# A change to a kernel

A Trainium2 kernel in raw Bass. Each change is traced through the code before it is run; then its result is given, and at the end why.

## The inputs

From the reference program:

~~~python
D_MODEL = 1024
BATCH = 1
SEQ = 256
DEPTH = 2
HEAD_DIM = 64
HEADS_PER_GROUP = 8
DILATION_GROUPS = ((128, 1), (512, 4), (2048, 16))
N_GROUPS = len(DILATION_GROUPS)
N_ATTN_HEADS = N_GROUPS * HEADS_PER_GROUP
QKV_WIDTH = N_ATTN_HEADS * HEAD_DIM
ATTN_OUT = HEADS_PER_GROUP * HEAD_DIM
CONV_WIDTH = D_MODEL
CONV_K = 3
D_FF = ((8 * D_MODEL // 3) + 127) // 128 * 128
IN_WIDTH = 3 * QKV_WIDTH + 3 * CONV_WIDTH + 2 * D_MODEL
NUM_BUCKETS = 32
MAX_DISTANCE = 2048
BLOCK = 128
N_SUB = 3
EPS = 1e-6
NEG_INF = -1e30
MLSTM_INNER = 2 * D_MODEL
MLSTM_HEADS = 4
MLSTM_HEAD_DIM = MLSTM_INNER // MLSTM_HEADS
MLSTM_CONV = 4
QKV_BLOCK = 4
MLSTM_CHUNK = 128
S5_GROUP = 16
S5_GROUPS = D_MODEL // S5_GROUP
S5_STATE = 64
S5_CHUNK = 128
DT_MIN = 0.001
DT_MAX = 0.1
D_FF_2 = 2816
N_EXPERTS = 8
TOP_K = 2
N_EVEN = (DEPTH + 1) // 2
N_ODD = DEPTH // 2
DEEPNORM_ALPHA = (2 * DEPTH) ** 0.25
DEEPNORM_BETA = (8 * DEPTH) ** -0.25
LN_EPS = 1e-5
_drawn_inputs = setup_inputs
def setup_inputs(seed=0):
    out = dict(first_inputs(seed))
    for name, value in second_inputs(seed + 1).items():
        if name != "x":
            out[name + "_2"] = value
    return out
def setup_inputs(seed=0):
    import zlib
    import numpy as np
    out = dict(_drawn_inputs(seed))
    spreads = {}
    factors = {'ada_b_2': 3.736,
     'ln_mix_g_2': 3.49,
     'ln_mix_b_2': 3.45,
     'ln_ffn_g_2': 3.708,
     'ln_ffn_b_2': 3.578,
     'mlstm_conv_b_2': 8.0,
     'mlstm_norm_w_2': 8.0,
     'mlstm_skip_2': 8.0,
     's5_lambda_re_2': 64.0,
     's5_lambda_im_2': 64.0,
     's5_b_re_2': 64.0,
     's5_b_im_2': 62.944,
     's5_c_re_2': 41.848,
     's5_c_im_2': 59.536,
     's5_log_dt_2': 60.096,
     's5_b_glu_2': 8.0}
    for name, (base, spread) in spreads.items():
        noise = np.random.default_rng([zlib.crc32(name.encode()), seed]).standard_normal(out[name].shape)
        drawn = base * np.exp(spread * noise) if base else spread * noise
        out[name] = __import__('jax').numpy.asarray(drawn.astype(out[name].dtype))
    for name, factor in factors.items():
        out[name] = (out[name] * factor).astype(out[name].dtype)
    return out
~~~

## The kernel

This version passes the check below. Parts that the changes do not touch are left out, as marked.

~~~python
from contextlib import ExitStack
import numpy as np
import concourse.bass as bass
from concourse import mybir
F32 = mybir.dt.float32
U32 = mybir.dt.uint32
I32 = mybir.dt.int32
ALU = mybir.AluOpType
ACT = mybir.ActivationFunctionType
AX = mybir.AxisListType.X
P = 128
D = 1024
S = 256
DEPTH = 2
DT = D // P
# ... lines 16 to 23 left out
QT = NG * HG * HD // P
VW = NG * HG * HD
MT = 16
# ... lines 27 to 44 left out
SLOTS = 3
# ... lines 46 to 49 left out
class Linear:
    def __init__(self, chunks, groups, width, source, adas=0, **also):
        self.chunks, self.groups, self.width, self.source = chunks, groups, width, source
        self.adas, self.also = adas, also
        self.full, self.free = [0] * LIN, [0] * LIN
        self.at = []
        for j in range(chunks):
            row = []
            for m in range(groups):
                b = (j * groups + m) % LIN
                row.append((b, self.full[b], self.free[b]))
                self.free[b] += 1
                if m < groups - 1:
                    self.full[b] += 1
            self.at.append(row)
            if j == SLOTS - 1:
                self.per_full, self.per_free = list(self.full), list(self.free)
        self.order = [(kind, n) for n in range(max(chunks, adas))
                      for kind, many in (("ada", adas), ("main", chunks)) if n < many]
        both = bool(chunks and adas)
        self.rounds = (min(chunks, adas) if both else max(chunks, adas)) // SLOTS
        self.step = 2 if both else 1
    def counts(self):
        c = {"chunk": self.chunks + self.adas, "of " + self.source: self.chunks, **self.also}
        for b in range(LIN):
            c[f"full{b}"] = self.full[b]
            c[f"free{b}"] = self.free[b]
        if self.adas:
            c["of ada"] = self.adas
        return c
class Rounds:
    def __init__(self, rounds, chunks, depth, source):
# ... lines 82 to 84 left out
        self.at, n = [], 0
        for groups in chunks:
# ... lines 87 to 94 left out
            self.at.append(row)
# ... lines 96 to 102 left out
class Sides:
    def __init__(self, edges, source):
        self.source, self.edges, self.parts = source, edges, len(edges) - 1
    def counts(self):
        return {"chunk": 2 * self.parts, "of " + self.source: 2, **{f"free{b}": 1 for b in range(LIN)}}
# ... lines 108 to 120 left out
def stages():
    up = lambda src, adas=0: Linear(11, 4, 32 * P, src, adas)
    down = lambda src: Linear(4, 2, 44 * P, src)
    norm = with_(uses(b5=1), squares=DT, most_squares=1, root=1, scaled=DT, h=DT)
    ln = with_(uses(b5=1, b6=1), mean=DT, squares=DT, root=1, h=DT)
    ln_after = with_(ln, most_x=1)
    ln_along = with_(ln, x_summed=DT)
    logits = with_(uses(b4=4, b5=4), maxima=1, probs=HG, bias_in=16)
    mix = uses(b4=4, b5=4, b6=1, b7=1)
# ... lines 130 to 136 stand in the diff
        "norm1": norm,
        "qk": Linear(6, 4, 32 * P, "w_qk", 6), "v": Linear(3, 4, 32 * P, "w_v"),
# ... lines 139 to 156 stand in the diff
        "gates": with_(uses(b4=1, b5=1), gate_logs=1, rows=1),
        "rows_t": with_(uses(b4=1, b5=1, b6=1), floor=1, decays=1),
        "scores": uses(b0=1, b1=1, b2=1, b3=1),
        "numer": with_(uses(b0=2, b1=2, b2=2, b3=2, b7=1), mvar=1, mroot=1, hn=1),
        "h_t": with_(uses(b0=2, b1=2, b2=2, b3=2), mh=1),
        "m_out": Linear(4, 2, 32 * P, "m_out"), "ln0": ln_after,
        "up3": up("up_3", 12), "down3": down("down_3"),
        "s5_b": {"s5_dt": 1, "s5_turns": 1, "s5_trig": 1, "s5_lags": 1, "s5_consts": 1, "s5_tables": 1, "s5_waves": 1},
# ... lines 165 to 168 left out
        "glu": Linear(4, 4, 32 * P, "glu"), "ln2": ln_along,
        "router": with_(uses(b4=2, b5=1), top=1, ratio=1, gate=1, picked=1),
# ... lines 171 to 179 left out
class Plan:
    def __init__(self):
        self.stage, self.base, self.period = {}, {}, {}
        total = {}
        for part, times in stages():
            start, run = dict(total), dict(total)
            for name, what in part.items():
                self.stage[name] = what
                self.base[name] = dict(run)
                for k, n in (what.counts() if not isinstance(what, dict) else what).items():
# ... lines 190 to 197 left out
class Place:
    def __init__(self, plan, name, rep=0):
        self.name, self.what, self.rep = name, plan.stage[name], rep
        self.base, self.period = plan.base[name], plan.period[name]
    def of(self, signal, k=0, i=0, per=0):
        n = self.base.get(signal, 0) + k
        for reg, step in ((self.rep, self.period.get(signal, 0)), (i, per)):
            if isinstance(reg, int):
# ... lines 206 to 209 left out
    def slot(self, pos, i=0, step=1):
        n = self.base.get("chunk", 0) + pos
        use = n // SLOTS
        for reg, per in ((self.rep, self.period["chunk"] // SLOTS), (i, step)):
            if isinstance(reg, int):
                use = use + reg * per
            elif per:
                use = reg * per + use
        return n % SLOTS, use
def walk(p, loop, main=None, ada=None):
    lin, do = p.what, {"main": main, "ada": ada}
    first = SLOTS * lin.step * lin.rounds
    if lin.rounds > 1:
        for i in loop(lin.rounds):
            for pos, (kind, n) in enumerate(lin.order[:SLOTS * lin.step]):
                if do[kind]:
                    do[kind](n, i, p.slot(pos, i, lin.step))
    else:
        first = 0
    for pos, (kind, n) in enumerate(lin.order):
        if pos >= first and do[kind]:
            do[kind](n, 0, p.slot(pos))
def loop_on(eng):
    def loop(times):
        with eng.Fori(0, times) as i:
            yield i
    return loop
def at(i, step, k):
    return i * step + k if not isinstance(i, int) else i * step + k
class Steps:
# ... lines 240 to 242 left out
    def one(self):
        self.n += 1
        return 1
    def count(self, but=0):
        n = self.n - but
        for reg, step in self.rounds:
            n = reg * step + n
        return n
    def loop(self, name, times):
        with self.eng.Fori(0, times) as i:
            start = self.n
            self.rounds.append((i, self.periods.get(name, 1)))
            yield i
            self.rounds.pop()
            self.periods[name] = self.n - start
        self.n = start + self.periods[name] * times
def vector_columns():
    cols, n = {}, 0
    for name, k in (("ada_b", DEPTH * 9 * DT), ("ada_b_2", DEPTH * 6 * DT),
# ... lines 262 to 268 left out
        cols[name] = n
        n += k
    return cols, n
VEC, VECS = vector_columns()
def build(nc, dram, out, periods):
    plan = Plan()
    with ExitStack() as ctx:
        sb = lambda name, shape, dt=F32: ctx.enter_context(nc.sbuf_tensor(name, shape, dt))
# ... lines 277 to 284 left out
        vec = sb("vec", [P, VECS])
        ident = sb("ident", [P, P])
        ones = sb("ones", [P, P])
        cond = sb("cond", [P, D])
        lvec = sb("lvec", [P, 6 * DT])
        mod = sb("mod", [P, 6 * DT])
        mod_next = sb("mod_next", [P, 6 * DT])
        ada_acc = sb("ada_acc", [P, 6 * DT])
        mod1 = sb("mod1", [P, 6 * DT])
        gain = sb("gain", [P, DT])
# ... lines 295 to 304 left out
        count = sb("count", [1, NE], I32)
# ... lines 306 to 309 left out
        vcol = lambda name, k=0, n=1: vec[:, VEC[name] + k:VEC[name] + k + n]
        mid, act2 = tiles(0, FT), tiles(FT, 2)
        qk = tiles(0, 2 * QT)
# ... lines 313 to 322 left out
        xm, zs, xc = tiles(0, MT), tiles(16, MT), tiles(32, MT)
# ... lines 324 to 382 left out
        dve_done = sem("dve_done")
        pool_done = sem("pool_done")
        block = ctx.enter_context(nc.Block())
        def place(name, rep=0):
            return Place(plan, name, rep)
# ... lines 388 to 391 left out
        def last_ada(p):
            return p.slot(p.what.order.index(("ada", p.what.adas - 1)))
        def group_end(p, j, m, i, where):
            if m == p.what.groups - 1:
                return chunk_done[where[0]], where[1] + 2
            b, k, _ = p.what.at[j][m]
            return bank_full[b], products(p, b, k, i, 0 if isinstance(i, int) else p.what.per_full[b])
        def round_end(p, c, m, i, after=0):
            n, b, k, _ = p.what.at[c][m]
            if m == len(p.what.at[c]) - 1:
                slot, use = p.slot(c, i)
                return chunk_done[slot], use + after + 2
            return bank_full[b], products(p, b, k + after * p.what.per_full[b], i, p.what.per_full[b])
# ... lines 405 to 408 left out
        def _(sp):
            for dst, src in ((x_tok, dram["x"]), (ident[:, :], dram["ident"]), (vec[:, :], dram["vec"]),
# ... lines 411 to 415 left out
            def stream(p):
                def load(source, width):
                    def chunk(n, i, where):
                        slot, use = where
                        src = dram[source][p.of("of " + source, n, i, SLOTS)]
                        sp.wait_ge(chunk_done[slot], use + 1)
                        sp.dma_start(ring[:, slot, 0:width], src).then_inc(chunk_in[slot], 16)
                    return chunk
                walk(p, loop_on(sp), load(p.what.source, p.what.width), load("ada", 32 * P))
            def stream_rounds(p):
                lin = p.what
                with sp.Fori(0, lin.rounds) as i:
                    src = dram[lin.source][p.of("of " + lin.source, 0, i, 1)]
                    for c, (lo, hi) in enumerate(zip(lin.edges, lin.edges[1:])):
                        slot, use = p.slot(c, i)
                        sp.wait_ge(chunk_done[slot], use + 1)
                        sp.dma_start(ring[:, slot, 0:hi - lo], src[:, lo:hi]).then_inc(chunk_in[slot], 16)
            def stream_sides(p):
                down = p.what
                for side in range(2):
                    src = dram[down.source][p.of("of " + down.source, side)]
                    for part, (lo, hi) in enumerate(zip(down.edges, down.edges[1:])):
                        slot, use = p.slot(side * down.parts + part)
                        sp.wait_ge(chunk_done[slot], use + 1)
                        sp.dma_start(ring[:, slot, 0:(hi - lo) * 512], src[:, lo * 512:hi * 512]).then_inc(chunk_in[slot], 16)
            for part, times in stages():
                names = [n for n in part if not isinstance(plan.stage[n], (dict, Made))]
# ... lines 443 to 460 left out
        def _(pe):
            loop = loop_on(pe)
            def chunk_landed(where):
                slot, use = where
                pe.wait_ge(chunk_in[slot], use * 16 + 16)
                return slot
            def close(ins, p, j, m, slot):
                b = p.what.at[j][m][0]
                if m == p.what.groups - 1:
# ... lines 470 to 472 left out
            def linear(p, moving, ready=None, after=None, reads_k=None):
                lin = p.what
                depth = lin.width // P // lin.groups
                def chunk(j, i, where):
                    slot = chunk_landed(where)
                    for m in range(lin.groups):
                        b, _, k_free = lin.at[j][m]
                        pe.wait_ge(bank_free[b], reads(p, b, k_free, i, 0 if isinstance(i, int) else lin.per_free[b]))
# ... lines 481 to 491 left out
                walk(p, loop, chunk)
            def norm(p):
# ... lines 494 to 498 left out
            def mean(p):
                pe.wait_ge(bank_free[5], reads(p, 5))
                if "most_x" in p.what:
# ... lines 502 to 522 left out
            def ffn(up, down, ready=None, after=None):
                linear(up, lambda k, n: h[:, k, :], ready)
                for b in range(LIN):
                    pe.wait_ge(bank_free[b], reads(down, b))
                linear(down, lambda k, n: mid[:, k, :], after=after)
            def v_product(p):
                for j in range(3):
                    slot = chunk_landed(p.slot(j))
                    for m in range(4):
                        b, _, k_free = p.what.at[j][m]
# ... lines 533 to 539 left out
            def logits(p, g):
                for n in range(HG):
                    b, off, f = 4 + n % 2, HD * (n % 2), g * HG // 2 + n // 2
                    q, k = qk[off:off + HD, f, :], qk[off:off + HD, QT + f, :]
# ... lines 544 to 599 left out
            with pe.Fori(0, DEPTH) as l:
                on = lambda name: place(name, l)
                norm(on("norm0"))
                ffn(on("up0"), on("down0"), on("norm0"))
                norm(on("norm1"))
                linear(on("qk"), lambda k, n: h[:, k, :], on("norm1"))
# ... lines 606 to 610 left out
                linear(on("cb"), lambda k, n: h[:, k, :])
                linear(on("gate_a"), lambda k, n: h[:, k, :])
# ... lines 613 to 622 left out
                linear(on("wo"), lambda k, n: merged[:, k, :])
                norm(on("norm2"))
                ffn(on("up2"), on("down2"), on("norm2"))
            norm(place("final_norm"))
            linear(place("xm"), lambda k, n: h[:, k, :], place("mod3"))
# ... lines 628 to 631 left out
            linear(place("vT"), lambda k, n: xm[:, n, :])
# ... lines 633 to 636 left out
            for t in range(TT):
                for b in range(LIN):
                    m = t * LIN + b
                    pe.wait_ge(bank_free[b], reads(p, b, t))
                    for n in range(4):
                        f = 4 * b + n
                        mm = pe.matmul(bank(b)[:, n * P:(n + 1) * P], xm[:, f, t * P:(t + 1) * P],
# ... lines 644 to 688 left out
            parts = lambda t: ((0, 0),) if t == 0 else ((P, 0), (S, 1))
            pe.wait_ge(bank_free[7], reads(p, 7))
            for n in range(MH):
                for t in range(TT):
                    for q, (c, s_t) in enumerate(parts(t)):
                        mm = pe.matmul(psum[:, 7 * 512 + t * MH + n:7 * 512 + t * MH + n + 1],
                                       score[:, n, c:c + P], ones[:, 0:1], start=(q == 0),
                                       stop=(q == len(parts(t)) - 1))
            mm.then_inc(signal["full7"], 1)
            for n in range(MH):
                for t in range(TT):
                    b, u = (2 * n + t) % LIN, (2 * n + t) // LIN
                    pe.wait_ge(bank_free[b], reads(p, b, u))
                    for q, (c, s_t) in enumerate(parts(t)):
                        mm = pe.matmul(bank(b), score[:, n, c:c + P], mv[:, s_t, n * 512:(n + 1) * 512],
                                       start=(q == 0), stop=(q == len(parts(t)) - 1))
# ... lines 705 to 717 left out
            linear(place("m_out"), lambda k, n: mh[:, k, :])
# ... lines 719 to 733 left out
            def kernels_out():
                p = place("s5_k")
                pe.wait_ge(signal["s5_lags"], place("s5_b").of("s5_lags", 1))
                for b in (4, 7):
# ... lines 738 to 748 left out
                    first = 4 if b == 7 else 0
                    pe.matmul(bank(b).rearrange("p (f c) -> p f c", f=4)[:, :, 0:32], ident[:, :],
                              skip[:, first:first + 4, :], start=False, stop=True).then_inc(bank_full[b], 1)
            ffn(place("up3"), place("down3"), place("ln0"), {2: kernels_out})
# ... lines 753 to 757 left out
            def states_in(q):
                b = 2 * (q % 2)
                pos = q // 2
                slot, use = place("s5_v").slot(1 + pos)
# ... lines 762 to 776 left out
            def lags_out():
                slot, use = place("s5_v").slot(0)
# ... lines 779 to 828 left out
            pe.wait_ge(signal["gate"], p.of("gate", 1))
# ... lines 830 to 843 left out
            def up_rounds(p, gp, width):
                lin = p.what
                columns = ((0, P // 2), (P // 2, P)) if width <= NARROW else ((0, P),)
                with pe.Fori(0, lin.rounds) as i:
                    for c, members in enumerate(lin.at):
                        slot = chunk_landed(p.slot(c, i))
                        for m, (n, b, _, k_free) in enumerate(members):
                            pe.wait_ge(bank_free[b], reads(p, b, k_free, i, lin.per_free[b]))
                            for k in range(lin.depth):
                                if c == 0 and m == 0:
                                    fb, use = gathered(k)
                                    pe.wait_ge(bank_free[fb], reads(gp, fb, use) + 1)
# ... lines 856 to 863 left out
            def expert(e, width):
# ... lines 865 to 875 left out
                for f in range(DT):
                    b, use = gathered(f)
                    pe.wait_ge(bank_free[b], reads(p, b, use))
# ... lines 879 to 884 left out
                down = p.what
                late = plan.stage["upE"].at[-1][-3:]
# ... lines 887 to 889 left out
                for side in range(2):
                    for part, (first, last) in enumerate(zip(down.edges, down.edges[1:])):
                        slot = chunk_landed(p.slot(side * down.parts + part))
                        if side == 0 and part == down.parts - 1:
                            for _, b, _, _ in late:
                                pe.wait_ge(bank_free[b], reads(p, b))
                        for n in reversed(range(lists)):
                            for k in range(first, last):
                                mm = pe.matmul(bank(2 * side + n)[0:slots(n), :],
                                               mid[:, k, n * P:n * P + slots(n)],
                                               ring[:, slot, (k - first) * 512:(k - first + 1) * 512],
# ... lines 901 to 915 left out
            with pe.Fori(0, NE) as e:
                many = pe.value_load(count[0:1, bass.ds(e, 1)], min_val=0, max_val=S)
# ... lines 918 to 933 left out
        def _(act):
            steps = Steps(act, periods["act"])
            def evacuate(p, mine, do):
                lin = p.what
                def chunk(j, i, where):
                    for m in mine:
                        b, _, k = lin.at[j][m]
                        act.wait_ge(*group_end(p, j, m, i, where))
                        do(j, m, i, half(b)).then_inc(bank_free[b], 1)
                walk(p, loop_on(act), chunk)
            def gated(p, func, buf, bias_col=None):
                lin = p.what
                def chunk(j, i, where):
                    for m in (0, 2):
                        b, _, k = lin.at[j][m]
                        act.wait_ge(*group_end(p, j, m, i, where))
                        act.wait_ge(bank_free[b + 1], reads(p, b + 1, k, i, 0 if isinstance(i, int) else lin.per_free[b]))
                        act.activation(buf[:, m // 2, :], half(b), func).then_inc(bank_free[b], 1)
                walk(p, loop_on(act), chunk)
# ... lines 953 to 955 left out
            def norm(p):
# ... lines 957 to 962 left out
                for k in range(DT):
                    act.wait_ge(signal["scaled"], p.of("scaled", k + 1))
                    act.activation(h[:, k, :], h[:, k, :], ACT.Identity, bias=mod[:, k:k + 1]).then_inc(signal["h"], 1)
# ... lines 966 to 990 left out
            act.wait_ge(signal["cond_in"], place("ada0").of("cond_in", 0))
            act.activation(cond[:, :], cond[:, :], ACT.Silu).then_inc(signal["cond_set"], 1)
            for b in range(LIN):
                act.wait_ge(bank_free[b], reads(place("norm0", 0), b))
            for l in steps.loop("layer", DEPTH):
                on = lambda name: place(name, l)
                norm(on("norm0"))
                gated(on("up0"), ACT.Silu, act2)
                norm(on("norm1"))
                evacuate(on("qk"), (0, 2), lambda j, m, i, ps:
                         act.activation(qk[:, at(i, 12, 4 * j + m), :], ps, ACT.Copy))
# ... lines 1002 to 1007 left out
                evacuate(on("gate_a"), range(4), lambda j, m, i, ps:
# ... lines 1009 to 1022 left out
                norm(on("norm2"))
                gated(on("up2"), ACT.Silu, act2)
            norm(place("final_norm"))
            evacuate(place("xm"), (0, 2), lambda j, m, i, ps:
                     act.activation(xm[:, at(i, 12, 4 * j + m), :], ps, ACT.Copy))
            evacuate(place("z"), range(4), lambda j, m, i, ps:
                     act.activation(zs[:, at(i, 12, 4 * j + m), :], ps, ACT.Silu))
            p = place("mconv")
            for f in range(MT):
                act.wait_ge(signal["conv"], p.of("conv", f + 1))
                e = act.activation(xc[:, f, :], xc[:, f, :], ACT.Silu, bias=vcol("mlstm_conv_b_2", f))
# ... lines 1034 to 1059 left out
            gated(place("up3"), ACT.Silu, act2)
# ... lines 1061 to 1063 left out
            act.activation(dt, vcol("s5_log_dt_2", 0, ST), ACT.Exp).then_inc(signal["s5_dt"], 1)
# ... lines 1065 to 1068 left out
            def kernels_in():
                p, kp = place("s5_v"), place("s5_k")
                slot, use = p.slot(0)
                act.wait_ge(chunk_done[slot], use + 1)
# ... lines 1073 to 1076 left out
                for b in (4, 7):
                    act.wait_ge(bank_full[b], products(kp, b))
                    first = 16 if b == 7 else 0
                    for j in range(SB):
                        for q in range(4):
                            e = act.activation(lags[32 * j:32 * j + 32, first + q:first + 16:4, 32 * j:P],
# ... lines 1083 to 1097 left out
            def inputs_in(g):
                p, b = place("s5_v"), 2 * (g % 2)
                slot, use = p.slot(1 + g // 4)
                if g % 4 == 0:
                    act.wait_ge(chunk_done[slot], use + 1)
# ... lines 1103 to 1133 left out
            for j in range(4):
                for m in (0, 2):
                    b, _, k = p.what.at[j][m]
# ... lines 1137 to 1139 left out
                    act.activation(val2[:, m // 2, :], half(b + 1), ACT.Sigmoid,
                                   bias=vcol("s5_b_glu_2", DT + f)).then_inc(bank_free[b + 1], 1)
# ... lines 1142 to 1149 left out
            for e in steps.loop("expert", NE):
# ... lines 1151 to 1156 left out
                lin = p.what
                with act.Fori(0, lin.rounds // 2) as i:
                    for c, members in enumerate(lin.at):
                        for m, (n, b, _, k) in enumerate(members):
                            act.wait_ge(*round_end(p, c, m, i))
                            act.activation(mid[:, at(i, lin.groups, n), :], half(b), ACT.Silu).then_inc(bank_free[b], 1)
                p = place("downE", e)
                for side in range(2):
                    slot, use = p.slot((side + 1) * p.what.parts - 1)
                    act.wait_ge(chunk_done[slot], use + 2)
# ... lines 1167 to 1175 left out
        def _(dve):
            steps = Steps(dve, periods["dve"])
            def loop(p):
                return lambda times: steps.loop(f"{p.name} chunks", times)
            def ada_sums(p):
                def chunk(n, i, where):
                    slot, use = where
                    dve.wait_ge(chunk_in[slot], use * 16 + 16)
                    for m in range(4):
                        c = 4 * n + m
                        col = ada_acc[:, c:c + 1] if isinstance(i, int) else ada_acc[:, bass.ds(i * 12 + c, 1)]
                        w = ring[:, slot, m * D:(m + 1) * D]
                        e = dve.scalar_tensor_tensor(w, w, 1.0, cond[:, :], ALU.mult, ALU.mult, accum_out=col)
                        if m < 3:
# ... lines 1190 to 1201 stand in the diff
                def chunk(j, i, where):
                    for m in mine:
                        dve.wait_ge(*group_end(p, j, m, i, where))
                        do(j, m, i, half(lin.at[j][m][0])).then_inc(bank_free[lin.at[j][m][0]], 1)
                walk(p, loop(p), chunk, sums)
            def gated(p, buf, dst, sums=None):
                lin = p.what
                def chunk(j, i, where):
                    for m in (1, 3):
                        b, _, k = lin.at[j][m]
                        dve.wait_ge(*group_end(p, j, m, i, where))
                        dve.wait_ge(bank_free[b - 1], reads(p, b - 1, lin.at[j][m - 1][2], i, 0 if isinstance(i, int) else lin.per_free[b - 1]) + 1)
                        o = dst[:, at(i, 6, 2 * j + m // 2), :]
                        dve.tensor_tensor(o, buf[:, m // 2, :], half(b), ALU.mult).then_inc(bank_free[b], 1)
                walk(p, loop(p), chunk, sums)
# ... lines 1217 to 1231 left out
            def add_to_x(p, scale, after):
                lin = p.what
                for j in range(lin.chunks):
                    for m in range(lin.groups):
                        f, b = j * lin.groups + m, lin.at[j][m][0]
                        if f > 1 and "most_squares" in after.what:
                            squares_so_far(after, f - 1)
                        elif f > 1:
                            for k in range(LIN):
                                dve.wait_ge(bank_free[k], reads(after, k) - 2 + (k < f) + (k + 4 < f))
                            x_so_far(after, f - 1)
                        dve.wait_ge(*group_end(p, j, m, 0, p.slot(j)))
                        dve.scalar_tensor_tensor(x[:, f, :], half(b), scale[:, f:f + 1], x[:, f, :],
                                                 ALU.mult, ALU.add).then_inc(bank_free[b], 1)
# ... lines 1246 to 1254 left out
            def norm(p, dst, gains):
# ... lines 1256 to 1258 left out
                                             ALU.mult, ALU.mult).then_inc(dve_done, steps.one())
                dve.wait_ge(dve_done, steps.count())
            def norm_mod(p):
                mean_square(p, 5, EPS)
                for k in range(DT):
                    dve.scalar_tensor_tensor(h[:, k, :], x[:, k, :], gain[:, k:k + 1], rms[:, :],
                                             ALU.mult, ALU.mult).then_inc(signal["scaled"], 1)
            def modulate(shift, scale):
# ... lines 1267 to 1281 stand in the diff
                    dve.wait_ge(bank_free[b], reads(p, b))
# ... lines 1283 to 1291 stand in the diff
                dve.wait_ge(bank_full[5], products(p, 5))
                dve.tensor_scalar(rms[:, :], half(5), 1.0 / D, None, ALU.mult).then_inc(bank_free[5], 1)
                dve.wait_ge(bank_free[5], reads(p, 5, 0) + 1)
                for k in range(DT):
                    dve.tensor_tensor(x[:, k, :], x[:, k, :], rms[:, :], ALU.subtract).then_inc(signal["mean"], 1)
                if meanwhile[1]:
                    meanwhile[1]()
                mean_square(p, 6, LN_EPS)
# ... lines 1300 to 1380 left out
            for b in range(LIN):
                dve.wait_ge(bank_full[b], products(p, b))
                dve.tensor_copy(x[:, 2 * b:2 * b + 2, :], bank(b)).then_inc(bank_free[b], 1)
            p = place("bias_rows")
            dve.wait_ge(bank_full[4], products(p, 4))
            dve.tensor_tensor(bias_row[:, 0:383], psum[0:NG * HG, 4 * 512:4 * 512 + 383], off_mask,
                              ALU.add).then_inc(bank_free[4], 1)
            dve.wait_ge(rows_out, 16)
# ... lines 1389 to 1395 stand in the diff
                on = lambda name: place(name, l)
                for b in range(LIN):
                    dve.wait_ge(bank_free[b], reads(on("norm0"), b))
                dve.tensor_copy(lvec[:, 0:3 * DT], vec[:, bass.ds(l * (3 * DT) + VEC["norm_g"], 3 * DT)]).then_inc(dve_done, steps.one())
# ... lines 1400 to 1416 stand in the diff
                gated(on("ccch"), cc2, u_t)
                mix(on("mix0"), 0)
                logits(on("logits1"), 1)
# ... lines 1420 to 1425 stand in the diff
                         dve.tensor_tensor(merged[:, 4 * j + m, :], sig_c[:, 4 * j + m, :], ps, ALU.mult))
                mix(on("mix2"), 2)
                combine(on("combine"), on("mix2"))
                p = on("attn_out")
                for m in range(DT):
                    b = p.what.at[0][m][0]
                    dve.wait_ge(*group_end(p, 0, m, 0, p.slot(0)))
                    dve.tensor_tensor(sig_a[:, m, :], sig_a[:, m, :], half(b), ALU.mult).then_inc(bank_free[b], 1)
# ... lines 1434 to 1459 stand in the diff
                                  None, ALU.mult).then_inc(dve_done, steps.one())
            dve.wait_ge(dve_done, steps.count())
            for lag in range(1, MC):
                for f in range(MT):
                    e = dve.scalar_tensor_tensor(xc[:, f, lag:S], xm[:, f, 0:S - lag],
                                                 vcol("mlstm_conv_w_2", (MC - 1 - lag) * MT + f),
                                                 xc[:, f, lag:S], ALU.mult, ALU.add)
                    if lag == MC - 1:
# ... lines 1468 to 1526 left out
            for f in range(MT):
                dve.tensor_scalar(xc[:, f, :], xc[:, f, :], vcol("mlstm_skip_2", f), None, ALU.mult).then_inc(dve_done, steps.one())
# ... lines 1529 to 1569 left out
            for f in range(MT):
                b, u = (f // 2) % LIN, f // 8
                if f % 2 == 0:
                    dve.wait_ge(bank_full[b], products(p, b, u))
                e = dve.scalar_tensor_tensor(mh[:, f, :], half(b, f % 2), vcol("mlstm_norm_w_2", f),
                                             xc[:, f, :], ALU.mult, ALU.add)
                if f % 2:
                    e.then_inc(bank_free[b], 1)
                else:
                    e.then_inc(dve_done, steps.one())
# ... lines 1580 to 1592 stand in the diff
            lr, li = vcol("s5_lambda_re_2", 0, ST), vcol("s5_lambda_im_2", 0, ST)
            def tt(o, a, b, op):
                dve.tensor_tensor(o, a, b, op).then_inc(dve_done, steps.one())
            def settled():
                dve.wait_ge(dve_done, steps.count())
            def times(out_r, out_i, a_r, a_i, k_r, k_i, first, second):
                kr, ki = (s(k).unsqueeze(2).to_broadcast([P, ST, 32]) for k in (k_r, k_i))
                tt(tmp_a, a_i, ki, ALU.mult)
# ... lines 1601 to 1604 left out
                tt(out_r, out_r, tmp_a, first)
# ... lines 1606 to 1678 left out
            down = place("down3")
            for f in range(DT):
                j, m = f // 2, f % 2
                b = down.what.at[j][m][0]
# ... lines 1683 to 1686 left out
                dve.wait_ge(*group_end(down, j, m, 0, down.slot(j)))
# ... lines 1688 to 1697 left out
            take_second(place("ln1"), 0, 6 * DT)
# ... lines 1699 to 1709 left out
            layer_norm(place("ln1"), vcol("ln_ffn_g_2", 0, DT), vcol("ln_ffn_b_2", 0, DT), (turns_first, turns_second))
            sp5 = place("s5")
            for half_of in range(2):
                for k in range(4 * half_of, 4 * half_of + 4):
                    dve.tensor_scalar(h[:, k, :], x[:, k, :], mod1[:, DT + k:DT + k + 1], mod[:, k:k + 1],
# ... lines 1715 to 1724 left out
            for q in range(4):
# ... lines 1726 to 1729 left out
                if q % 2:
                    slot, use = place("s5_v").slot(1 + q // 2)
                    dve.wait_ge(chunk_done[slot], use + 2)
# ... lines 1733 to 1761 left out
            for j in range(4):
                for m in (0, 2):
                    b, _, k = p.what.at[j][m]
                    f = 2 * j + m // 2
                    dve.wait_ge(*group_end(p, j, m, 0, p.slot(j)))
                    dve.wait_ge(bank_free[b + 1], reads(p, b + 1, p.what.at[j][m + 1][2]) + 1)
                    dve.scalar_tensor_tensor(y_t[:, f, :], half(b), vcol("s5_b_glu_2", f),
# ... lines 1769 to 1774 left out
            layer_norm(place("ln2"), vcol("ln_mix_g_2", DT, DT), vcol("ln_mix_b_2", DT, DT))
# ... lines 1776 to 1780 left out
            gate = small[:, 64:80].rearrange("p (t n) -> p t n", t=TT)
# ... lines 1782 to 1800 left out
            for t in range(TT):
                dve.tensor_scalar(gate[:, t, :], iota8[:, :], idx[:, t, 0:1], small[:, 132 + t:133 + t],
# ... lines 1803 to 1806 left out
            dve.tensor_tensor(gate, gate, gate2, ALU.add).then_inc(dve_done, steps.one())
# ... lines 1808 to 1811 left out
            for t in range(TT):
                e = dve.scalar_tensor_tensor(chosen[:, t * NE:(t + 1) * NE], iota8[:, :], idx[:, t, 0:1], gate2[:, t, :],
                                             ALU.is_equal, ALU.add)
                if t == TT - 1:
                    e.then_inc(signal["gate"], 1)
# ... lines 1817 to 1832 left out
            dve.tensor_copy(listed[:, 0:NE, TT:2 * TT], gate.rearrange("p t e -> p e t")).then_inc(dve_done, steps.one())
# ... lines 1834 to 1851 left out
            for e in steps.loop("expert", NE):
# ... lines 1853 to 1855 left out
                for f in range(1, DT, 2):
                    b, use = gathered(f)
                    dve.wait_ge(bank_full[b], products(p, b, use))
                    dve.tensor_copy(h[:, f, :], half(b)).then_inc(bank_free[b], 1)
                p = place("upE", e)
                lin = p.what
                for i in steps.loop("upE rounds", lin.rounds // 2):
                    for c, members in enumerate(lin.at):
                        for m, (n, b, _, k) in enumerate(members):
                            dve.wait_ge(*round_end(p, c, m, i, lin.rounds // 2))
                            o = mid[:, at(i, lin.groups, n), :]
                            dve.tensor_tensor(o, o, half(b), ALU.mult).then_inc(bank_free[b], 1)
                pick(at(e, 1, 1))
                p = place("downE", e)
                for side in range(2):
                    slot, use = p.slot((side + 1) * p.what.parts - 1)
                    dve.wait_ge(chunk_done[slot], use + 2)
# ... lines 1873 to 1883 left out
            layer_norm(place("ln3"), vcol("ln_ffn_g_2", DT, DT), vcol("ln_ffn_b_2", DT, DT))
# ... lines 1885 to 1890 left out
        def _(pool):
# ... lines 1892 to 1896 left out
            def load_cond(row):
                src = bass.AP(dram["cond"].tensor, row * D, [[0, P], [1, D]])
# ... lines 1899 to 1904 left out
            src = bass.AP(dram["bias_rows"].tensor, P - 1, [[383, NG * HG], [-1, P], [1, S]])
            pool.dma_start(dram["bias_table"], src).then_inc(table_out, 16)
            pool.wait_ge(table_out, 16)
            for l in range(DEPTH):
                for g in range(NG):
                    p = place(f"logits{g}", l)
                    if g:
                        before = place(f"logits{g - 1}", l)
                        pool.wait_ge(bank_free[4], reads(before, 4, 3) + 1)
                        pool.wait_ge(bank_free[5], reads(before, 5, 3) + 1)
                    else:
                        for b in range(LIN):
# ... lines 1917 to 1923 stand in the diff
                pool.wait_ge(bank_free[b], reads(place("gates"), b))
            pool.dma_start(w_gate_m, dram["m_gates"]).then_inc(mgate_in, 16)
            pool.dma_start(tri, dram["tri"]).then_inc(mgate_in, 16)
            for b in range(LIN):
                pool.wait_ge(bank_free[b], reads(place("ln0"), b))
            for dst, name in ((b_re, "s5_b_re"), (b_im, "s5_b_im"), (c_re, "s5_c_re"), (c_im, "s5_c_im"),
                              (skip[:, :, :], "s5_skip"), (steps_s5[:, :], "steps")):
                pool.dma_start(dst, dram[name]).then_inc(s5_in, 16)
# ... lines 1932 to 1985 left out
        "steps": np.tile(np.arange(1, NB + 1, dtype=np.float32), (P, 1)),
    }
def layout(a):
    qkv = 3 * VW
    cat = lambda parts: np.concatenate(parts, axis=0)
# ... lines 1991 to 1993 left out
    arrays = {
        "x": a["x"].reshape(TT, P, D).transpose(1, 0, 2),
        "vec": np.concatenate([columns(s5_states(name, a[name])) for name in VEC], axis=1),
# ... lines 1997 to 2000 left out
        "up": cat([paired(a["ffn_w_gate"][l, n], a["ffn_w_up"][l, n]) for l in two for n in range(2)]),
        "down": cat([by_tile(a["ffn_w_down"][l, n], 2) for l in two for n in range(2)]),
# ... lines 2003 to 2005 left out
        "w_cb": cat([by_tile(part(l, 0), 4) for l in two]),
        "w_gates": cat([by_tile(part(l, n), 4) for l in two for n in (3, 4)]),
# ... lines 2008 to 2010 left out
        "m_xm": by_tile(a["mlstm_w_in_2"][0][:, 0:MT * P], 4),
        "m_z": by_tile(a["mlstm_w_in_2"][0][:, MT * P:], 4),
# ... lines 2013 to 2016 left out
        "m_out": by_tile(a["mlstm_w_out_2"][0], 2),
# ... lines 2018 to 2052 left out
~~~

## The check

Each version is built for the chip and then run in the instruction-level simulator with its race detector on. The run must end, and the outputs must be finite and agree with the reference within bounds. A version can fail by a data race, a semaphore race, a deadlock, NaN or inf, wrong values, a read of memory that it has not written, or a refusal by the build. The simulator fills memory that was never written with NaN and refuses most reads of bytes that still belong to an earlier tile.

## Change 1, to the kernel above

~~~diff
--- before.py
+++ after.py
@@ -130,7 +130,7 @@
     prologue = {
         "load_x": with_(uses(b0=1, b1=1, b2=1, b3=1), cond_in=16, cond_set=1),
         "bias_rows": uses(b4=1),
-        "ada0": Linear(0, 4, 32 * P, "none", adas=6),
+        "ada0": Linear(0, 4, 32 * P, "none", adas=4),
     }
     layer = {
         "norm0": norm, "up0": up("up", 6), "down0": down("down"),
@@ -139,18 +139,18 @@
         "logits0": logits,
         "ccch": Linear(4, 4, 32 * P, "w_ccch"),
         "mix0": mix, "logits1": logits,
-        "cb": Linear(2, 4, 32 * P, "w_cb"), "gate_a": Linear(2, 4, 32 * P, "w_gates"),
+        "cb": Linear(2, 4, 32 * P, "w_cb"), "gate_a": Linear(2, 4, 32 * P, "w_gates", 2),
         "mix1": mix, "logits2": logits,
         "gate_b": Linear(2, 4, 32 * P, "w_gates"), "conv_out": Linear(2, 4, 32 * P, "w_conv_out"),
         "mix2": mix, "combine": with_(uses(b6=1, b7=1), shift=1, weights=1, mixed=1),
         "attn_out": Linear(1, 8, 32 * P, "w_attn_out", merged=1),
         "wo": Linear(2, 4, 32 * P, "w_o"), "cond": {"cond_in": 16, "cond_set": 1},
-        "norm2": norm, "up2": up("up", 6), "down2": down("down"),
+        "norm2": norm, "up2": up("up", 4), "down2": down("down"),
     }
     second = {
         "final_norm": with_(norm, scaled=0, h=0),
         "mod3": {"h": DT},
-        "xm": Linear(4, 4, 32 * P, "m_xm", 3), "z": Linear(4, 4, 32 * P, "m_z", 3),
+        "xm": Linear(4, 4, 32 * P, "m_xm", 4), "z": Linear(4, 4, 32 * P, "m_z", 4),
         "mconv": {"conv": MT, "xc": 1},
         "q": Linear(1, 16, 16 * P, "m_q"), "k": Linear(1, 16, 16 * P, "m_k"),
         "vT": Linear(1, 16, 16 * P, "m_v"), "vtok": Linear(1, 8, 16 * P, "m_v_again"),
@@ -1190,12 +1190,13 @@
                             e.then_inc(dve_done, steps.one())
                     e.then_inc(chunk_done[slot], 1)
                 return chunk
-            def ada_next(p, col, bias_cols):
-                n = 4 * p.what.adas
+            def ada_next(p, *parts):
                 slot, use = last_ada(p)
                 dve.wait_ge(chunk_done[slot], use + 2)
-                dve.tensor_tensor(mod_next[:, col:col + n], ada_acc[:, 0:n], bias_cols,
-                                  ALU.add).then_inc(dve_done, steps.one())
+                first = 0
+                for to, bias_cols, n in parts:
+                    dve.tensor_tensor(to, ada_acc[:, first:first + n], bias_cols, ALU.add).then_inc(dve_done, steps.one())
+                    first += n
                 dve.wait_ge(dve_done, steps.count())
             def evacuate(p, mine, do, sums=None):
                 lin = p.what
@@ -1267,15 +1268,12 @@
                 for k in range(DT):
                     dve.tensor_scalar(h[:, k, :], x[:, k, :], mod1[:, scale + k:scale + k + 1],
                                       mod[:, shift + k:shift + k + 1], ALU.mult, ALU.add).then_inc(signal["h"], 1)
-            def take_first(p, sub, half_gate):
+            def take_first(p, sub):
                 for b in range(LIN):
                     dve.wait_ge(bank_free[b], reads(p, b))
-                dve.tensor_copy(mod[:, 0:3 * DT], mod_next[:, 0:3 * DT]).then_inc(dve_done, steps.one())
-                dve.wait_ge(dve_done, steps.count())
-                dve.scalar_tensor_tensor(gain[:, :], mod[:, DT:2 * DT], 1.0,
+                dve.tensor_copy(mod[:, 0:2 * DT], mod_next[:, 0:2 * DT]).then_inc(dve_done, steps.one())
+                dve.scalar_tensor_tensor(gain[:, :], mod_next[:, DT:2 * DT], 1.0,
                                          lvec[:, sub * DT:(sub + 1) * DT], ALU.add, ALU.mult).then_inc(dve_done, steps.one())
-                if half_gate:
-                    dve.tensor_scalar(mod[:, 2 * DT:3 * DT], mod[:, 2 * DT:3 * DT], 0.5, None, ALU.mult).then_inc(dve_done, steps.one())
                 dve.wait_ge(dve_done, steps.count())
             def take_second(p, a, z):
                 for b in range(LIN):
@@ -1283,9 +1281,14 @@
                 dve.tensor_copy(mod[:, a:z], mod_next[:, a:z]).then_inc(dve_done, steps.one())
                 dve.tensor_scalar(mod1[:, a:z], mod_next[:, a:z], 1.0, None, ALU.add).then_inc(dve_done, steps.one())
                 dve.wait_ge(dve_done, steps.count())
-            def ada_b(n, l=0):
-                c = VEC["ada_b"] + n * 3 * DT
-                return vec[:, c:c + 3 * DT] if isinstance(l, int) else vec[:, bass.ds(l * (9 * DT) + c, 3 * DT)]
+            def ada_b(n, a, z, l=0):
+                c = VEC["ada_b"] + n * 3 * DT + a * DT
+                cols = vec[:, c:c + (z - a) * DT] if isinstance(l, int) else vec[:, bass.ds(l * (9 * DT) + c, (z - a) * DT)]
+                return cols, (z - a) * DT
+            new_shift_scale, gate_cols = mod_next[:, 0:2 * DT], mod[:, 2 * DT:3 * DT]
+            def halve_gate():
+                dve.tensor_scalar(gate_cols, gate_cols, 0.5, None, ALU.mult).then_inc(dve_done, steps.one())
+                dve.wait_ge(dve_done, steps.count())
             def layer_norm(p, g, b, meanwhile=(None, None)):
                 if meanwhile[0]:
                     meanwhile[0]()
@@ -1389,7 +1392,7 @@
             p = place("ada0")
             dve.wait_ge(signal["cond_set"], p.of("cond_set", 0))
             walk(p, loop(p), None, ada_sums(p))
-            ada_next(p, 0, ada_b(0))
+            ada_next(p, (new_shift_scale, *ada_b(0, 0, 2)))
             for f in range(1, DT - 1):
                 squares_so_far(place("norm0", 0), f)
             for l in steps.loop("layer", DEPTH):
@@ -1400,17 +1403,17 @@
                 dve.tensor_copy(lvec[:, 3 * DT:6 * DT],
                                 vec[:, bass.ds(l * (3 * DT) + VEC["conv_w"], 3 * DT)]).then_inc(dve_done, steps.one())
                 dve.wait_ge(dve_done, steps.count())
-                gate = mod[:, 2 * DT:3 * DT]
-                take_first(on("norm0"), 0, True)
+                take_first(on("norm0"), 0)
                 norm_mod(on("norm0"))
                 gated(on("up0"), act2, mid, ada_sums(on("up0")))
-                ada_next(on("up0"), 0, ada_b(1, l))
-                add_to_x(on("down0"), gate, on("norm1"))
-                take_first(on("norm1"), 1, False)
+                ada_next(on("up0"), (gate_cols, *ada_b(0, 2, 3, l)), (new_shift_scale, *ada_b(1, 0, 2, l)))
+                halve_gate()
+                add_to_x(on("down0"), gate_cols, on("norm1"))
+                take_first(on("norm1"), 1)
                 norm_mod(on("norm1"))
                 evacuate(on("qk"), (1, 3), lambda j, m, i, ps:
                          dve.tensor_copy(qk[:, at(i, 12, 4 * j + m), :], ps), ada_sums(on("qk")))
-                ada_next(on("qk"), 0, ada_b(2, l))
+                ada_next(on("qk"), (gate_cols, *ada_b(1, 2, 3, l)), (new_shift_scale, *ada_b(2, 0, 2, l)))
                 evacuate(on("v"), (1, 3), lambda j, m, i, ps:
                          dve.tensor_copy(vtok[:, m // 2, j * 512 + S:(j + 1) * 512], ps))
                 logits(on("logits0"), 0)
@@ -1420,6 +1423,8 @@
                 conv(on("cb"))
                 evacuate(on("cb"), range(4), lambda j, m, i, ps:
                          dve.tensor_tensor(conv_t[:, 4 * j + m, :], conv_t[:, 4 * j + m, :], ps, ALU.mult))
+                walk(on("gate_a"), loop(on("gate_a")), None, ada_sums(on("gate_a")))
+                ada_next(on("gate_a"), (mod_next[:, 2 * DT:3 * DT], *ada_b(2, 2, 3, l)))
                 mix(on("mix1"), 1)
                 logits(on("logits2"), 2)
                 evacuate(on("conv_out"), range(4), lambda j, m, i, ps:
@@ -1434,26 +1439,28 @@
                 for b in range(LIN):
                     dve.wait_ge(bank_free[b], reads(on("wo"), b))
                 dve.tensor_tensor(merged[:, :, :], merged[:, :, :], sig_a[:, :, :], ALU.add).then_inc(signal["merged"], 1)
-                add_to_x(on("wo"), gate, on("norm2"))
+                add_to_x(on("wo"), gate_cols, on("norm2"))
                 dve.wait_ge(signal["cond_set"], on("cond").of("cond_set", 1))
-                take_first(on("norm2"), 2, True)
+                take_first(on("norm2"), 2)
+                dve.tensor_scalar(gate_cols, mod_next[:, 2 * DT:3 * DT], 0.5, None, ALU.mult).then_inc(dve_done, steps.one())
+                dve.wait_ge(dve_done, steps.count())
                 norm_mod(on("norm2"))
                 gated(on("up2"), act2, mid, ada_sums(on("up2")))
-                ada_next(on("up2"), 0, ada_b(3, l))
-                add_to_x(on("down2"), gate, place("norm0", at(l, 1, 1)))
+                ada_next(on("up2"), (new_shift_scale, *ada_b(3, 0, 2, l)))
+                add_to_x(on("down2"), gate_cols, place("norm0", at(l, 1, 1)))
             p = place("final_norm")
             norm(p, x, vcol("final_g", 0, DT))
-            take_second(place("mod3"), 0, 3 * DT)
+            take_second(place("mod3"), 0, 2 * DT)
             modulate(0, DT)
-            rest = VEC["ada_b_2"] + 3 * DT
+            rest = VEC["ada_b_2"] + 2 * DT
             evacuate(place("xm"), (1, 3), lambda j, m, i, ps:
                      dve.tensor_copy(xm[:, at(i, 12, 4 * j + m), :], ps), ada_sums(place("xm")))
-            ada_next(place("xm"), 3 * DT, vec[:, rest:rest + 12])
+            ada_next(place("xm"), (mod_next[:, 2 * DT:4 * DT], vec[:, rest:rest + 2 * DT], 2 * DT))
             for b in range(LIN):
                 dve.wait_ge(bank_free[b], reads(place("z"), b))
             p = place("z")
             walk(p, loop(p), None, ada_sums(p))
-            ada_next(p, 3 * DT + 12, vec[:, rest + 12:rest + 24])
+            ada_next(p, (mod_next[:, 4 * DT:6 * DT], vec[:, rest + 2 * DT:rest + 4 * DT], 2 * DT))
             p = place("mconv")
             for f in range(MT):
                 dve.tensor_scalar(xc[:, f, :], xm[:, f, :], vcol("mlstm_conv_w_2", (MC - 1) * MT + f),
@@ -1580,13 +1587,13 @@
             for b in range(LIN):
                 dve.wait_ge(bank_free[b], reads(place("m_out"), b))
             dve.tensor_tensor(mh[:, :, :], mh[:, :, :], zs[:, :, :], ALU.mult).then_inc(signal["mh"], 1)
-            take_second(place("m_out"), 3 * DT, 6 * DT)
+            take_second(place("m_out"), 2 * DT, 6 * DT)
             scale_x()
             add_to_x(place("m_out"), mod1[:, 2 * DT:3 * DT], place("ln0"))
             layer_norm(place("ln0"), vcol("ln_mix_g_2", 0, DT), vcol("ln_mix_b_2", 0, DT))
             modulate(3 * DT, 4 * DT)
             gated(place("up3"), act2, mid, ada_sums(place("up3")))
-            ada_next(place("up3"), 0, vcol("ada_b_2", 6 * DT, 6 * DT))
+            ada_next(place("up3"), (mod_next[:, :], vcol("ada_b_2", 6 * DT, 6 * DT), 6 * DT))
             scale_x()
             p = place("s5_b")
             s = lambda k: s5s[:, k, :]
@@ -1917,7 +1924,7 @@
                             pool.wait_ge(bank_free[b], reads(place("norm1", l), b))
                     src = dram["bias_table"][g * HG:(g + 1) * HG].rearrange("h i j -> i h j")
                     pool.dma_start(bias[:, :, :], src).then_inc(signal["bias_in"], 16)
-                slot, use = last_ada(place("qk", l))
+                slot, use = last_ada(place("gate_a", l))
                 pool.wait_ge(chunk_done[slot], use + 2)
                 load_cond(l)
             for b in range(LIN):
~~~

### Trace

**Step 1: hunks in order.**
1. `ada0` goes from adas=6 to 4. This moves `chunk` and `of ada` bases, ring slots and `chunk_done`/`chunk_in` values.
2. `gate_a` gains 2 adas, `up2` drops 6 to 4, and `xm` and `z` go 3 to 4 each.
3. `ada_next` takes several (destination, bias, n) parts, reading `ada_acc` and writing `mod` or `mod_next`.
4. `take_first` copies only 2*DT columns and computes `gain` from `mod_next`; its halving is gone.
5. `ada_b` returns (columns, n); `new_shift_scale`, `gate_cols` and `halve_gate` are new.
6. The DVE prologue and layer body use them, and DVE walks the adas of `gate_a`.
7. `mod3`, `xm`, `z` and `m_out` get new column ranges; `up3` only gets the new call form.
8. Pool reloads `cond` after the last ada of `gate_a`, not of `qk`.

**Step 2: ring arithmetic.** `slot` uses `self.period["chunk"] // SLOTS`, so the layer period must be a multiple of 3. Layer chunks now: up0 17, down0 4, qk 12, v 3, ccch 4, cb 2, gate_a 4, gate_b 2, conv_out 2, attn_out 1, wo 2, up2 15, down2 4. The sum is 72, giving 24 uses per slot per layer. The base moves from 6 to 4, so the first layer chunk has n=4: slot 1, use 1. Both come from `n % SLOTS` and `n // SLOTS`, so no alignment of the base is needed. Rounds of up0 and qk advance 6 chunks, or 2 uses, with `step` 2. After `z` the total is 4+144+8+8=164; formerly 6+144+7+7=164. Everything from `mconv` on keeps its slots.

**Step 3: do the changed walks still cover every chunk?** `ada0`: rounds = 4//3 = 1, so `first = 0` and four adas run unrolled at positions 0 to 3. `last_ada` is slot 0, use 1, waiting for 3. `up2`: rounds = min(11,4)//3 = 1, unrolled: four ada/main pairs, then main 4 to 10. With integer `i`, `at(0, 6, 2*j + m//2)` reaches 21 at j=10, m=3, the last of 22 tiles that 44*P over two groups implies. `gate_a`: rounds 0, order ada0, main0, ada1, main1. `per_full` is never set for two chunks, but every use sits behind an integer test or `per_free` behind the same test, and the visible `group_end` does this too. `xm` and `z`: rounds 1, eight alternating positions. SP, PE, ACT and DVE take `where` from the same `walk`.

**Step 4: which weights reach which columns?** One ada chunk gives 4 columns; DT is 8.
- Prologue: chunks 0–3, columns 0–15, the shift and scale of sub 0.
- Layer 0 up0: chunks 4–9, columns 16–39: gate 0 (8) and sub 1 shift/scale (16). The parts read `ada_acc` 0:8 and 8:24, matching.
- qk: chunks 10–15, columns 40–63: gate 1, then sub 2 shift/scale.
- gate_a: chunks 16–17, columns 64–71: gate 2.
- up2: chunks 18–21, columns 72–87: shift/scale of the next layer.

The period of `of ada` is 6+6+2+4=18, as before. Layer 1 ends at chunk 40, column 160, which is 144+16. `xm` then gives second-part columns 16–31, `z` 32–47, and up3 the last 48.

Biases: `ada_b(3, 0, 2, l)` at l=1 starts at `ada_b`+144, which is `ada_b_2` because that name follows immediately in `vector_columns`. `rest` is `ada_b_2`+16, agreeing with `xm`. All operand pairs have equal widths 8, 16 or 48.

**Step 5: are gates halved in the right subs?** Previously `take_first` halved for subs 0 and 2. Now `halve_gate()` follows up0's `ada_next`, nothing follows qk's, and the norm2 site multiplies `mod_next[:, 2*DT:3*DT]` by 0.5 into `gate_cols`. `halve_gate` works in place after the wait on `dve_done` that ends `ada_next`, and waits again before `add_to_x`. These reads after writes are covered, as the Trainium skill's VectorE page requires: it says DRAIN alone does not make a same-engine dependency safe.

**Step 6: can a gate be overwritten while still needed?** up0 writes `gate_cols`; the previous reader is `add_to_x(down2)`, whose instructions increment `bank_free`. The waits on `reads(on("norm0"), b)` for all four banks precede it. qk's write follows `take_first(on("norm1"), 1)`, which waits for every down0 evacuation. The norm2 write follows `take_first(on("norm2"), 2)`, which waits for every wo evacuation. ACT reads `mod[:, k:k+1]` only for k below 8, so early gate writes in columns 16–23 miss it.

Gate 2 is parked in `mod_next[:, 16:24]`. Between gate_a and norm2 nothing writes there; qk wrote only 0:16. It is written in each layer before its read.

**Step 7: `take_first` loses a wait.** The copy writes `mod[:, 0:2*DT]`, while `gain` now reads `mod_next`, not `mod`. The two are independent, and the final `dve_done` wait covers both before `norm_mod`.

**Step 8: the new DVE work at `gate_a`; can it deadlock?** DVE waits `chunk_in` for adas at positions 0 and 2. Position 0's slot was last used three chunks earlier, by ccch's last chunk; position 2's predecessor is cb main1. PE and DVE have finished those by program order. Main0 and main1 need PE and ACT, whose `gate_a` evacuation precedes ACT's own mix1, while DVE reaches mix1 only after its adas. An ACT evacuation that needed DVE's mix1 would have blocked PE already on main1's banks, so no new cycle arises. `ada_acc` was read by qk's `ada_next`, which waited for completion.

**Step 9: `cond`.** Pool now waits for gate_a position 2 at `use + 2`, the increment of the last ada's final DVE instruction; the skill calls VectorE's queue strict FIFO. So `load_cond(l)` overwrites only after all readers. In layer 1 gate_a still sees row 0, and up2 sees the new row after DVE's `cond_set` wait before norm2. Pool's earlier waits for logits1 are met by DVE before gate_a. ACT's Silu lines are left out.

**Step 10: second part.** `take_second(mod3, 0, 16)` reads up2's columns, and `modulate(0, DT)` needs exactly these. `m_out` takes 16:48, written by `xm` (16:32) and `z` (32:48), before `mod1[:, 16:24]` is read. up3 writes all 48 after that read has been waited for. The name `gate` is dropped; the printed later use has its own definition.

**Step 11: weighing.** Bases, columns, cond rows and hazards agree. The riskiest new access is Pool's later overwrite of `cond`, closed by `last_ada(place("gate_a", l))` with `use + 2`. What remains is the unseen SP lines 443–460 and ACT's `cond` lines. The forecast is a pass.

Verdict before the run: it passes the check (chance of passing: 91 in 100).

### Result

The version passed the check.

## Why change 1 passed

A near version failed with a data race:

~~~text
RaceCondition: Single-core race (core 0)
READ(cond) without proper synchronization with prior op WRITE(cond) that updates cond_in to 32, but this READ only waited on cond_in >= 16. The prior op is SDMA packets on SWDGE queue 0 (qPoolDynamic) engines 0,1,2,3,4,5,6,7,8,9,10,11,12,13,14,15 (#6 on engine 0).
Prior Instruction I-10924 :  PL DMACopy wait:S[chunk_done2]>=13 out=[dt.float32@cond_set:[[1024, 128], [1, 1024]]] in=[dt.float32@in_cond_dram_set:[[0, 128], [1, 1024]]] queue=qPoolDynamic mode=Copy oob_is_err=True cce_op=AluOpType.bypass single_packet=False ant_dge_precooked=False  update:S[cond_in]+=16
[cut]
~~~

From that version to this one:

~~~diff
--- before.py
+++ after.py
@@ -1925,5 +1925,5 @@
                     src = dram["bias_table"][g * HG:(g + 1) * HG].rearrange("h i j -> i h j")
                     pool.dma_start(bias[:, :, :], src).then_inc(signal["bias_in"], 16)
-                slot, use = last_ada(place("qk", l))
+                slot, use = last_ada(place("gate_a", l))
                 pool.wait_ge(chunk_done[slot], use + 2)
                 load_cond(l)
~~~

The easiest place to break was `cond`. Change 1 gives `gate_a` two ada chunks, and DVE multiplies them by `cond` through `ada_sums(on("gate_a"))`. Those reads now come after the last ada of `qk`, while Pool reloads `cond` once per layer. The passing version holds Pool back with `last_ada(place("gate_a", l))` and `use + 2`.

The near version kept `last_ada(place("qk", l))`. In layer 0, `qk` starts at chunk 4+17+4 = 25 and its last ada is position 10. That is chunk 35, slot 2, use 11, so Pool waits for 13: exactly the message's `wait:S[chunk_done2]>=13`. The DMA then raises `cond_in` to 32 while a READ of `cond` had waited only for 16. The shown message cuts the reader's name, but in the printed code the only reads of `cond` between the two versions' waits in layer 0 are the `gate_a` adas, and moving the wait past them removed the race.

With the fix, `gate_a` starts at chunk 46 and its last ada is chunk 48: slot 0, use 16, wait 18. That last increment follows the final DVE read; by the skill pages VectorE's queue is strict FIFO. The next ada readers, in `up2`, come after DVE's `cond_set` wait.

The deciding rule comes from the message and the code: a buffer that another engine reloads may be overwritten only after its last reader is known to have finished (here by that reader's signal), and later readers must wait for the new load. A chip run is not run.

The trace in hindsight. The forecast was right. Step 9 decided it: Pool's wait moved to `gate_a` position 2, after every old-row reader, and step 11 named this as the riskiest access. Recounted: 72 chunks per layer, 164 before `mconv`, 18 adas per layer, and `gate_a` predecessors at chunks 43 and 45 all agree. The result settles, for the simulator, the doubt over the unseen SP lines and ACT's `cond` lines. Step 8's claim on the order of ACT's evacuation and ACT's own mix1 rested partly on left-out lines, and step 9 itself says that ACT's Silu lines are left out.

To carry over. When a change adds later readers of a buffer that another engine reloads, check that the reload's wait names the new last reader and that the following readers wait for the new load.
